# A change to a kernel

A Trainium2 kernel in Tile. Each change is traced through the code before it is run; then its result is given, and at the end why.

## The inputs

From the reference program:

~~~python
D_MODEL = 1024
BATCH = 1
SEQ = 256
DEPTH = 2
DEC_BATCH = 8
DEC_SEQ = 16
PAST_LEN = 512
CHUNK = 64
Q_BLOCK = 128
N_EVEN = (DEPTH + 1) // 2
N_ODD = DEPTH // 2
EPS = 1e-6
SB_HEADS = 8
SB_HEAD_DIM = 64
SB_WIDTH = SB_HEADS * SB_HEAD_DIM
SB_SCALE = 1.0 / math.sqrt(SB_HEAD_DIM)
CONV_DIM = D_MODEL // 2
CONV_W = 3
SGU_CHUNK = 128
SGU_GROUPS = 4
SGU_DIM = D_MODEL // 2
SGU_GROUP_DIM = SGU_DIM // SGU_GROUPS
MLA_HEADS = 8
Q_LORA = 384
KV_LORA = 256
NOPE_DIM = 64
ROPE_DIM = 32
V_DIM = 64
ROPE_THETA = 10000.0
MLA_SCALE = 1.0 / math.sqrt(NOPE_DIM + ROPE_DIM)
D_FF = 4 * D_MODEL
EVEN_SPLITS = (SB_WIDTH, 2 * SB_WIDTH, 3 * SB_WIDTH, 3 * SB_WIDTH + CONV_DIM, 3 * SB_WIDTH + 2 * CONV_DIM)
EVEN_IN = 3 * SB_WIDTH + 3 * CONV_DIM
EVEN_MIX = SB_WIDTH + CONV_DIM
ODD_SPLITS = (SGU_DIM, 2 * SGU_DIM, 2 * SGU_DIM + Q_LORA, 2 * SGU_DIM + Q_LORA + KV_LORA)
ODD_IN = 2 * SGU_DIM + Q_LORA + KV_LORA + ROPE_DIM
ODD_MIX = SGU_DIM + MLA_HEADS * V_DIM
~~~

The reference program's inputs, by name, type and shape:

~~~text
x_prompt: float32 [1, 256, 1024]
x_sample: float32 [8, 16, 1024]
cache_sb_k: float32 [1, 8, 512, 8, 64]
cache_sb_v: float32 [1, 8, 512, 8, 64]
state_conv: float32 [1, 8, 2, 512]
cache_mla_ckv: float32 [1, 8, 512, 256]
cache_mla_kpe: float32 [1, 8, 512, 32]
mix_pre_g: float32 [2, 1024]
mix_post_g: float32 [2, 1024]
ffn_pre_g: float32 [2, 1024]
ffn_post_g: float32 [2, 1024]
even_w_in: float32 [1, 1024, 3072]
even_w_conv: float32 [1, 3, 512]
even_w_out: float32 [1, 1024, 1024]
odd_w_in: float32 [1, 1024, 1696]
sgu_ln_g: float32 [1, 512]
sgu_ln_b: float32 [1, 512]
sgu_w_s: float32 [1, 4, 128, 128]
sgu_b_s: float32 [1, 4, 128]
mla_q_norm_g: float32 [1, 384]
mla_kv_norm_g: float32 [1, 256]
mla_w_uq: float32 [1, 384, 768]
mla_w_uk: float32 [1, 8, 64, 256]
mla_w_uv: float32 [1, 8, 256, 64]
odd_w_out: float32 [1, 1024, 1024]
ffn_w_up: float32 [2, 1024, 4096]
ffn_w_down: float32 [2, 4096, 1024]
~~~

## The kernel

This version passes the check below. Parts that the changes do not touch are left out, as marked.

~~~python
from contextlib import ExitStack, nullcontext
import numpy as np
import concourse.bass as bass
import concourse.tile as tile
from concourse import mybir
from concourse._compat import with_exitstack
F32 = mybir.dt.float32
F32R = mybir.dt.float32r
AF = mybir.ActivationFunctionType
ALU = mybir.AluOpType
AX = mybir.AxisListType
P = 128
D = 1024
KT = D // P
TP, NB, TS = 256, 8, 16
TOK = TP + NB * TS
NT = TOK // P
PAST = 512
EPS = 1e-6
H = 8
NPAIR = H // 2
# ... lines 22 to 25 left out
RING = 2 * KL
# ... lines 27 to 29 left out
def encoder_step_kernel(ctx: ExitStack, tc: tile.TileContext, a):
    nc = tc.nc
    mm, act, vec, pool = nc.tensor.matmul, nc.scalar.activation, nc.vector, nc.gpsimd
    tt, stt = nc.vector.tensor_tensor, nc.vector.scalar_tensor_tensor
    const = ctx.enter_context(tc.tile_pool(name="const", bufs=1))
    res = ctx.enter_context(tc.tile_pool(name="res", bufs=1))
    ring = ctx.enter_context(tc.tile_pool(name="ring", bufs=4))
    wk = ctx.enter_context(tc.tile_pool(name="wk", bufs=1))
    ps = ctx.enter_context(tc.tile_pool(name="ps", bufs=1, space=bass.MemoryType.PSUM))
    def psum(tag):
        return ps.tile([P, 512], F32, name="ps_" + tag, tag=tag, bufs={"mm": 3, "at": 3, "aux": 2}[tag])
# ... lines 41 to 56 left out
    def xs(k):
        return XS["h"][k], XS["l"][k]
# ... lines 59 to 68 left out
    ident = const.tile([P, P], F32, name="ident")
# ... lines 70 to 77 left out
    def split_into(hi, lo, src, eng=vec):
        nc.scalar.copy(hi, src)
        eng.tensor_tensor(out=lo, in0=src, in1=hi.bitcast(F32), op=ALU.subtract)
# ... lines 81 to 84 left out
    def chunk(src, between=None, eng=vec):
        n = src.shape[-1]
        raw, hi, lo = raw_tile(), hi_tile(), ring.tile([P, RING], F32R, name="wlo")
        pieces = len(between) if between else 1
        for i in range(pieces):
            sl = slice(i * n // pieces, (i + 1) * n // pieces)
            nc.sync.dma_start(out=raw[:, sl], in_=src[:, sl])
            split_into(hi[:, sl], lo[:, sl], raw[:, sl], eng)
            if between:
                between[i]()
        return hi, lo
# ... lines 96 to 107 left out
        mm(out, w[0], x_[0], start=start, stop=False)
        mm(out, w[0], x_[1], start=False, stop=False)
        return mm(out, w[1], x_[0], start=False, stop=stop)
    def cut(pair, sl):
        return pair[0][:, sl], pair[1][:, sl]
# ... lines 113 to 115 left out
    def rstd_tokens(t, n):
        pt = psum("aux")
# ... lines 118 to 122 left out
    def rstd_bcast(tiles, n, name, w=pones, after=None):
        pt = psum("aux")
        for j, t in enumerate(tiles):
            with tc.issue_after(after) if after and j == 0 else nullcontext():
                last = mm(pt[:, :TOK], w, t, start=(j == 0), stop=(j == len(tiles) - 1))
        if after:
            keep_warm(last.ins, 12)
        r = wk.tile([P, TOK], F32, name=name, tag="rpost" if name == "rkb" else name)
        rsqrt(r, pt[:, :TOK], n)
        return r
    def square_acc(acc, src, first, order=lambda ins: ins, eng=pool):
# ... lines 134 to 141 left out
    class OutNorm:
        def __init__(self, g_post):
            self.acc = wk.tile([P, TOK], F32, name="acc")
            self.g_post = g_post
            self.last = None
        def put(self, o, m, p_, after):
            if m < KT - 1:
                square_acc(self.acc, p_, m == 0)
            else:
                self.after = after
                self.last = wk.tile([P, TOK], F32, name="sql", tag="t15", bufs=4)
                self.last_square = act(out=self.last, in_=p_, func=AF.Square).ins
            vec.tensor_scalar(out=o[m], in0=p_, scalar1=gain(self.g_post, m), scalar2=None, op0=ALU.mult)
        def rstd(self):
            return rstd_bcast([self.acc, self.last], D, "rpost", after=self.after)
    class Norms:
# ... lines 158 to 174 left out
        def hi(self, k):
            return act(out=xs(k)[0], in_=x[k], func=AF.Copy, scale=gain(self.g_pre, k))
        def lo(self, k):
            h, l = xs(k)
# ... lines 179 to 185 left out
        def add_square(self, k):
            self.last_add = keep(tt(out=self.acc, in0=self.acc, in1=self.sq[k], op=ALU.add)).ins
        def prep(self, c):
            if not self.o:
                for k in (2 * c, 2 * c + 1):
                    if k == 0:
                        vec.tensor_scalar(out=xs(k)[0], in0=x[k], scalar1=gain(self.g_pre, k), scalar2=None, op0=ALU.mult)
                    else:
                        self.hi(k)
                    self.lo(k)
            elif c == 0:
                h, l = xs(0)
# ... lines 198 to 202 left out
                for step in self.ORDER.split():
# ... lines 204 to 208 left out
                    elif step[0] == "h":
                        keep(self.hi(k))
                    elif step[0] == "l":
                        keep(self.lo(k))
# ... lines 213 to 216 left out
        def squares(self):
            self.sq = {}
            order = (1, 2, 3, 4, 5, 6, 7, 0)
            for i, k in enumerate(order):
# ... lines 221 to 225 left out
    def pre_rstd(acc):
        h = wk.tile([P, TOK], F32R, name="acch", tag="t15", bufs=4)
        l = wk.tile([P, TOK], F32R, name="accl", tag="t15", bufs=4)
        split_into(h, l, acc)
        return rstd_bcast([h, l], D, "rb", ponesr)
    later, begun = [], []
    def group(src, order, evac, norm=None, between=None, tags=("mm", "mm", "mm", "at"), fifth=None):
        pss = [psum(t) for t in tags]
        for i, c in enumerate(order):
            with tc.issue_after(norm.last_square) if norm and norm.last_square and i >= 2 else nullcontext():
                w = chunk(src[c], between and between[c])
            if i == 0 and fifth is not None:
                begun.append((psum("at"), chunk(fifth)))
            if norm:
                norm.prep(c)
            for kk in range(2):
                k = 2 * c + kk
                h, l = xs(k)
                first, last = i == 0 and kk == 0, i == KT // 2 - 1 and kk == 1
                ws = [cut(w, slice(kk * 512 + m * P, kk * 512 + (m + 1) * P)) for m in range(4)]
                for w_, p_ in zip(ws, pss):
                    mm(p_[:, :TOK], w_[0], h, start=first, stop=False)
                    mm(p_[:, :TOK], w_[1], h, start=False, stop=False)
                for p_, w_ in begun if first else ():
                    mm(p_[:, :TOK], w_[0][:, :P], h, start=True, stop=False)
                    mm(p_[:, :TOK], w_[1][:, :P], h, start=False, stop=False)
                for w_, p_ in zip(ws, pss):
                    ins = mm(p_[:, :TOK], w_[0], l, start=False, stop=last)
                for p_, w_ in begun if first else ():
                    mm(p_[:, :TOK], w_[0][:, :P], l, start=False, stop=False)
        def leave():
            for m, p_ in enumerate(pss):
                evac(m, p_[:, :TOK], ins.ins)
        wide["n"] = 4
        later.append(leave)
    def dense(src, mts, rhs, nk, evac, eng=vec, tag=None):
        for i, m in enumerate(mts):
            k0 = len(begun)
            if k0:
                p_, w = begun.pop()
                wide["n"] += 1
            else:
                p_ = psum(tag) if tag else psum_dense()
            for c in range(0, nk, KT):
                if not k0:
                    w = chunk(src[i] if nk <= KT else src[i, c // KT], eng=eng)
                for kk in range(k0, min(KT, nk)):
                    k = c + kk
                    ins = mm3(p_[:, :TOK], cut(w, slice(kk * P, (kk + 1) * P)), rhs(k), k == 0, k == nk - 1)
                    if i == 1 and k == nk // 2:
                        with tc.issue_after(ins.ins):
                            while later:
                                later.pop(0)()
            if i == 0 and later:
                later.append(lambda m=m, p_=p_, ins=ins: evac(m, p_[:, :TOK], ins.ins))
            else:
                evac(m, p_[:, :TOK], ins.ins)
    def token_major(src, evac):
        pss = [psum("mm") for _ in range(NT)]
        for c in range(KT // 2):
            w = chunk(src[c])
            for kk in range(2):
                k = 2 * c + kk
                h, l = xs(k)
# ... lines 290 to 301 stand in the diff
            nrm.put(o, m, p_, after)
        group(src[0], order, evac, **kw)
        wide["on"] = True
        dense(src[1], range(4, 8), xs, KT, evac)
        return nrm
    NF = 4 * KT
    LAST = 3
    def turn(k):
        pt = psum("aux")
        for t in range(NT):
            nc.tensor.transpose(out=pt[:, t * P:(t + 1) * P], in_=x[k][:, t * P:(t + 1) * P], identity=ident)
        nc.scalar.copy(x[k], pt[:, :TOK])
    def down_last(hp, hh, hl):
        gb = hp.tile([P, D], F32, name="gb")
        nc.sync.dma_start(out=gb, in_=a["g_last"])
        xt = xall.rearrange("p k (t c) -> p t k c", t=NT)
        pss = [[psum(tag) for tag in ("mm", "at")] for _ in range(NT)]
        def product(t, k, w, halves=range(2)):
            sl = slice(t * P, (t + 1) * P)
            for j in halves:
                out, hi, lo = pss[t][j], w[0][:, j * 512:(j + 1) * 512], w[1][:, j * 512:(j + 1) * 512]
                mm(out, hh[k][:, sl], hi, start=(k == 0), stop=False)
                mm(out, hh[k][:, sl], lo, start=False, stop=False)
                mm(out, hl[k][:, sl], hi, start=False, stop=(k == NF - 1))
        def finish(t):
            ss = wk.tile([P, 2], F32, name="ss", bufs=2)
            parts = []
            for j in range(2):
                act(out=psum("aux"), in_=pss[t][j], func=AF.Square, accum_out=ss[:, j:j + 1])
# ... lines 331 to 333 left out
                for i in range(2):
                    parts.append(wk.tile([P, 256], F32, name="part", tag="t15", bufs=4))
                    tt(out=parts[-1], in0=pss[t][j][:, i * 256:(i + 1) * 256],
# ... lines 337 to 340 left out
            for i, y in enumerate(parts):
# ... lines 342 to 346 left out
        for k in range(NF - LAST):
            w = chunk(a["w_down_last"][k])
            for t in range(NT):
                product(t, k, w)
        ws = [chunk(a["w_down_last"][k]) for k in range(NF - LAST, NF)]
        for t in range(NT):
# ... lines 353 to 356 left out
    def mlp(layer, norm):
# ... lines 358 to 360 left out
        with tc.tile_pool(name=f"mlp{layer}", bufs=1) as hp:
            def up(m, p_, _):
                if not rbs:
                    rbs.append(pre_rstd(norm.acc))
# ... lines 365 to 372 left out
                if layer and m >= NF - KT:
                    turn(m - NF + KT)
            group(a["w_up_r"][layer], range(4), up, norm, fifth=a["w_up"][layer][0])
            dense(a["w_up"][layer], range(4, NF), xs, KT, up)
# ... lines 377 to 380 left out
            o = [wk.tile([P, TOK], F32, name="o0", tag="rqb")]
            o += [res.tile([P, TOK], F32, name=f"o{k}", tag=f"xl{k}") for k in range(1, KT)]
            def down(m, p_, after):
                nrm.put(o, m, p_, after)
            dense(a["w_down"], range(KT), lambda k: (hh[k], hl[k]), NF, down)
# ... lines 386 to 388 left out
    def split_mix(k, src):
        split_into(XS["h"][k], XS["l"][k], src)
    def softplus(hp, z, n, out, order=None, **dims):
# ... lines 392 to 398 left out
    def even_layer(norm):
        rbs = []
        with tc.tile_pool(name="even", bufs=1) as hp:
            o = [hp.tile([P, TOK], F32, name=f"o{k}") for k in range(KT)]
            q, k_ = o[:NPAIR], o[NPAIR:]
            v = [hp.tile([P, 512], F32, name=f"v{t}") for t in range(NT)]
            evacs = []
            def qk(m, p_, _):
# ... lines 407 to 409 left out
                if m < NPAIR:
                    evacs.append(stt(out=q[m], in0=p_, scalar=0.125, in1=rb, op0=ALU.mult, op1=ALU.mult))
                else:
                    tt(out=k_[m - NPAIR], in0=p_, in1=rb, op=ALU.mult)
                    pool.dma_start(out=a["o_sbk"][:, m - NPAIR, :], in_=k_[m - NPAIR])
            def nothing():
                pass
# ... lines 417 to 421 left out
            dense(a["w_k"], range(4, 8), xs, KT, qk)
            rb, r = rbs
            wide["on"] = False
            load("ident", ident)
            masks = []
            with tc.issue_after(evacs[NPAIR - 1].ins):
                vec.tensor_copy(identr, ident)
                for n, w_ in (("sb_mask_new", 512), ("sb_mask", TOK), ("trin", P)):
                    m_ = load(n, hp.tile([P, 512], F32, name="sp_e", bufs=3)[:, :w_])
                    masks.append(hp.tile([P, w_], F32R, name=n, tag="wT" if w_ == 512 else n, bufs=2 if w_ == 512 else 1))
# ... lines 432 to 436 left out
            def vev(t, p_):
                act(out=v[t], in_=p_, func=AF.Copy, scale=r[:, t:t + 1])
                pool.dma_start(out=a["o_sbv"][:, t, :], in_=v[t])
            for _ in token_major(a["w_v"], vev):
                pass
# ... lines 442 to 455 left out
            for h in range(H):
                p, e = h // 2, h % 2
                rows = slice(e * 64, e * 64 + 64)
# ... lines 459 to 511 left out
            products = conv_products()
            def fill(n):
                for _ in zip(range(n), products):
                    pass
            init = hp.tile([P, NB], F32, name="init")
            nones128 = nones.broadcast_to([P, P])
            def new_scores():
# ... lines 519 to 522 left out
                for e in range(2):
                    rows = slice(e * 64, e * 64 + 64)
# ... lines 525 to 529 left out
            def new_sums(zs):
                ws = []
                for e in range(2):
                    fill(5 * e)
                    add_sums(zs[e], spn[:, :, e::2, :].rearrange("p b g i -> p g b i"), 512, True)
                    ws.append(hp.tile([P, 512], F32, name="w", tag="cum", bufs=2))
                    act(out=ws[e], in_=zs[e], func=AF.Exp)
                return ws
            def new_bias():
                sps = hp.tile([P, P], F32, name="sps", tag="pm", bufs=2)
                vec.reduce_sum(sps, spn.rearrange("p b h i -> p (h i) b"), axis=AX.X)
                pi = psum("aux")
                mm(pi[:, :NB], sps, bsel, start=True, stop=True)
                vec.tensor_copy(init, pi[:, :NB])
            def new_values(ws):
                po = psum("aux")
                for e in range(2):
                    rows = slice(e * 64, e * 64 + 64)
                    for p in range(NPAIR):
                        h = 2 * p + e
                        mm(po[rows, p * P:(p + 1) * P], v[2][:, h * 64:h * 64 + 64], ws[e][:, p * P:(p + 1) * P],
                           start=True, stop=True, tile_position=(0, e * 64))
                nc.scalar.copy(att[:, :, TP:], po.rearrange("p (g t) -> p g t", g=NPAIR))
            kcs, vcs = {}, {}
            def load_past(to, name, b):
                to[b] = []
                for c in range(2):
                    to[b].append(hp.tile([P, 2, PAST], F32, name=name, tag="c", bufs=6))
# ... lines 558 to 561 left out
            def past_scores(b):
                kc = kcs.pop(b)
                z = psum("at")
                for p in range(NPAIR):
                    mm(z[32 * p:32 * p + 32, :], qbd[:, p, b, :], kc[p // 2][:, p % 2, :], start=True, stop=True,
                       tile_position=(0, 32 * p))
                load_past(vcs, "sb_v", b)
                return z
            def past_weights(b, z):
                sp = hp.tile([P, 512], F32, name="sp", bufs=2)
                softplus(hp, z, 512, sp)
                w = hp.tile([P, 512], F32, name="cum", bufs=2)
                vec.tensor_tensor_scan(out=w, data0=ones, data1=sp, initial=0.0, op0=ALU.mult, op1=ALU.add)
                tt(out=w, in0=z, in1=w, op=ALU.subtract)
                act(out=w, in_=w, func=AF.Exp, bias=init[:, b:b + 1])
                return w
            def past_turn(w):
                pt = psum("mm")
                for k in range(4):
                    nc.tensor.transpose(out=pt[:, k * P:(k + 1) * P], in_=w[:, k * P:(k + 1) * P], identity=ident)
                wT = hp.tile([P, 512], F32, name="wT", bufs=2)
                nc.scalar.copy(wT, pt)
                return wT
            def past_values(b, wT):
                vc = vcs.pop(b)
                po = psum("aux")
                for k in range(4):
                    for p in range(NPAIR):
# ... lines 590 to 594 left out
            def past_add(b, pm):
                pa = psum("aux")
                mm(pa[:, :64], pm, sel, start=True, stop=True)
                dst = att[:, :, TP + b * 16:TP + (b + 1) * 16]
                tt(out=dst, in0=pa[:, :64].rearrange("p (g i) -> p g i", g=NPAIR), in1=dst, op=ALU.add)
            def prompt_mask():
                z = psum("at")
                mm(z[:, :TOK], identr, masks[1], start=True, stop=False)
                return z
            def prompt_scores(h, z):
                p, e = h // 2, h % 2
                rows = slice(e * 64, e * 64 + 64)
                mm(z[:, 0:256], k_[p][rows, 0:128], q[p][rows, 0:256], start=False, stop=False)
                mm(z[:, 256:384], k_[p][rows, 128:256], q[p][rows, 128:256], start=False, stop=True)
# ... lines 609 to 617 left out
            def prompt_values(p, ws):
                po = psum("aux")
                for t, (cols, src) in enumerate(((slice(0, 256), slice(0, 256)), (slice(128, 256), slice(256, 384)))):
                    for e in range(2):
                        h = 2 * p + e
                        mm(po[e * 64:e * 64 + 64, cols], v[t][:, h * 64:h * 64 + 64], ws[e][:, src], start=(t == 0),
                           stop=(t == 1), tile_position=(0, e * 64))
                nc.scalar.copy(att[:, p, :TP], po[:, :TP])
            with tc.manual_schedule(engines={mybir.EngineType.PE}):
# ... lines 627 to 629 left out
                z0 = past_scores(0)
                load_keys(2)
                fill(30)
                news = new_sums(zs)
                fill(6)
                new_bias()
                z1 = past_scores(1)
                new_values(news)
                past = [past_weights(0, z0), past_weights(1, z1)]
                fill(15)
                ws, pm, prompt = [], None, None
                for i in range(NB):
                    wT = past_turn(past.pop(0))
                    if prompt:
                        ws.append(prompt_sums(*prompt))
# ... lines 645 to 649 left out
                    if i + 2 < NB:
                        past.append(past_weights(i + 2, past_scores(i + 2)))
                    else:
                        fill(14)
# ... lines 654 to 656 left out
                    fill(28 if i + 2 < NB else 14)
                ws.append(prompt_sums(*prompt))
                past_add(NB - 1, pm)
                fill(12)
                prompt_values(NPAIR - 1, ws)
                fill(300)
# ... lines 663 to 669 left out
            for p in range(NPAIR):
                split_mix(p, att[:, p, :])
            nrm = out_proj((a["w_out_e_r"], a["w_out_e"]), o, [2, 3, 0, 1], G_MIX_POST, tags=("at", "mm", "mm", "at"))
            return Norms(nrm, o, G_FFN_PRE)
    def rope(hp, src, dst, rows):
        sw = wk.tile([P, TOK], F32, name="rp_s", tag="t15", bufs=4)
        vec.stream_shuffle(sw[:rows], src, list(range(16, 32)) + list(range(16)))
        tt(out=sw[:rows], in0=sw[:rows], in1=ring_t["sin"][:rows], op=ALU.mult)
        tt(out=dst, in0=src, in1=ring_t["cos"][:rows], op=ALU.mult)
        tt(out=dst, in0=dst, in1=sw[:rows], op=ALU.add)
# ... lines 680 to 686 stand in the diff
                ring_t[n] = load(n, cs[:, i * TOK:(i + 1) * TOK])
            maskr = hp.tile([P, TOK], F32R, name="maskr")
            mask = hp.tile([P, PAST], F32, name="pr", bufs=2)[:, :TOK]
            nc.sync.dma_start(out=mask, in_=a["mla_mask"])
            qc = [hp.tile([P, TOK], F32, name=f"sg{i}") for i in range(3)]
            kv = [hp.tile([P, TOK], F32, name=f"kv{i}") for i in range(2)]
            kpe = hp.tile([P, TOK], F32, name="kpe")
            accq = wk.tile([P, TOK], F32, name="acc")
            acck = wk.tile([P, TOK], F32, name="acck", tag="t15", bufs=4)
            kz = []
            def lat(m, p_, _):
# ... lines 698 to 700 left out
                if m < 3:
                    tt(out=qc[m], in0=p_, in1=rb, op=ALU.mult)
                    square_acc(accq, qc[m], m == 0, eng=vec)
                elif m < 5:
                    tt(out=kv[m - 3], in0=p_, in1=rb, op=ALU.mult)
                    square_acc(acck, kv[m - 3], m == 3, eng=vec)
                else:
                    kz.append(wk.tile([P, TOK], F32, name="kz", tag="t15", bufs=4))
# ... lines 709 to 711 left out
            dense(a["w_lat"], range(4, 6), xs, KT, lat)
# ... lines 713 to 718 left out
            def vev(t, p_):
                act(out=vn[t], in_=p_, func=AF.Copy, scale=r[:, t:t + 1])
            def layer_norm(t):
                st = hp.tile([P, 6], F32, name="bst", bufs=2)
                vec.bn_stats(st, vn[t])
                mv = hp.tile([P, 2], F32, name="bag", bufs=2)
                vec.bn_aggr(mv, st)
                rv = hp.tile([P, 1], F32, name="brv", bufs=2)
                rsqrt(rv, mv[:, 1:2], 1)
                stt(out=vn[t], in0=vn[t], scalar=mv[:, 0:1], in1=lng, op0=ALU.subtract, op1=ALU.mult)
# ... lines 729 to 737 stand in the diff
                qch.append(hp.tile([P, TOK], F32R, name=f"qch{c}", tag=f"att{c}"))
# ... lines 739 to 746 stand in the diff
            for c in range(2):
                stt(out=kv[c], in0=kv[c], scalar=small[:, SM_KVG + c:SM_KVG + c + 1], in1=rkb, op0=ALU.mult,
                    op1=ALU.mult)
                split_into(kvh[c], kvl[c], kv[c][:, :TP], vec)
            rope(hp, kz[0], kpe, P)
            vec.tensor_copy(maskr, mask)
            q8 = [o[h][:, :TP] for h in range(H)]
            k8 = hp.tile([P, NPAIR, 2, TP], F32, name="k8")
            pool.memset(k8[96:128, :, 0, :], 0.0)
            pool.memset(k8[0:32, :, 1, :], 0.0)
            for e, rows in enumerate((slice(64, 96), slice(32, 64))):
                nc.sync.dma_start(out=k8[rows, :, e, :],
                                  in_=kpe[rows, :TP].rearrange("p (g t) -> p g t", g=1).broadcast_to([32, NPAIR, TP]))
            for p in range(NPAIR):
                pool.memset(q8[2 * p][96:128, :], 0.0)
                pool.memset(q8[2 * p + 1][0:32, :], 0.0)
            qn = [o[2 * p][:, TP:] for p in range(NPAIR)]
            qst = hp.tile([96, NB, H, TS], F32R, name="qst")
            def ev(on_vec, out, src):
                if on_vec:
                    vec.tensor_scalar(out=out, in0=src, scalar1=MLA_SCALE, scalar2=None, op0=ALU.mult)
                else:
                    act(out=out, in_=src, func=AF.Copy, scale=MLA_SCALE)
            def qev(m, p_, _):
                if m < NPAIR:
                    for e in range(2):
                        rows = slice(e * 64, e * 64 + 64)
                        ev((m + e) % 2, q8[2 * m + e][rows, :], p_[rows, :TP])
                    ev(m % 2, qn[m], p_[:, TP:])
                else:
# ... lines 777 to 781 left out
                    split_into(qs[:, 0, :], qs[:, 1, :], qp[:, TP:])
                    for j in range(4):
                        h = (m - NPAIR) * 4 + j
                        src = slice(32 * j, 32 * j + 32)
                        for r, copy in enumerate((nc.scalar.copy, vec.tensor_copy)):
                            copy(qst[32 * r:32 * r + 32, :, h, :], qs[src, r, :].rearrange("p (b i) -> p b i", b=NB))
                        dst = slice(32, 64) if h % 2 else slice(64, 96)
                        nc.sync.dma_start(out=q8[h][dst, :], in_=qp[src, :TP])
                    if m == NPAIR + 1:
                        pool.dma_start(out=qst[64:96], in_=qst[0:32])
            def prompt_keys():
                w = chunk(a["w_ukc"], eng=vec)
                for p in range(NPAIR):
                    p_ = psum("at")
                    for c in range(2):
                        mm3(p_[:, :TP], cut(w, slice(c * 512 + p * P, c * 512 + (p + 1) * P)), (kvh[c], kvl[c]), c == 0,
                            c == 1)
                    vec.tensor_copy(k8[0:64, p, 0, :], p_[0:64, :TP])
# ... lines 800 to 810 stand in the diff
                for t in range(2):
                    p_ = psum("at")
                    sl = slice(t * P, (t + 1) * P)
                    for c in range(2):
                        wv = cut(w, slice(c * 512, (c + 1) * 512))
                        mm(p_, kvh[c][:, sl], wv[0], start=(c == 0), stop=False)
                        mm(p_, kvh[c][:, sl], wv[1], start=False, stop=False)
                        mm(p_, kvl[c][:, sl], wv[0], start=False, stop=(c == 1))
                    nc.scalar.copy(vt[t], p_)
            ql = []
            def latent_queries():
                qlh = hp.tile([P, 2, NB, H, TS], F32R, name="qlh")
                qll = hp.tile([P, 2, NB, H, TS], F32R, name="qll")
# ... lines 824 to 850 stand in the diff
            heads = []
            def prompt_scores(h):
                p, e = h // 2, h % 2
                s = psum("at")
                mm(s[:, :TOK], identr, maskr, start=True, stop=False)
                mm(s[:, 0:128], q8[h][:, 0:128], k8[:, p, e, 0:128], start=False, stop=False)
                mm(s[:, 128:384], q8[h][:, 128:256], k8[:, p, e, :], start=False, stop=True)
                nm = hp.tile([P, 2], F32, name="nm", bufs=2)
                sm = hp.tile([P, 2], F32, name="sm", bufs=2)
                pr = hp.tile([P, TOK], F32, name="prp", bufs=2)
                qs = (slice(0, 128), slice(128, 384))
# ... lines 862 to 870 left out
            def prompt_weights(pr):
                pt = psum("aux")
                for i in range(3):
                    nc.tensor.transpose(out=pt[:, i * P:(i + 1) * P], in_=pr[:, i * P:(i + 1) * P], identity=ident)
                pT = hp.tile([P, TOK], F32, name="pTp", bufs=2)
                nc.scalar.copy(pT, pt[:, :TOK])
                heads.append(pT)
            def prompt_values(p):
                po = psum("aux")
                for t, (cols, src) in enumerate(((slice(0, 256), slice(0, 256)), (slice(128, 256), slice(256, 384)))):
                    for h in (2 * p, 2 * p + 1):
                        e = h % 2
                        mm(po[e * 64:e * 64 + 64, cols], vt[t][:, h * 64:h * 64 + 64], heads[h][:, src], start=(t == 0),
                           stop=(t == 1), tile_position=(0, e * 64))
                nc.scalar.copy(att[p][:, :TP], po[:, :TP])
            def rope_keys(b):
                raw, hi = raw_tile()[0:96, :], hi_tile()[0:96, :]
                r3 = raw.rearrange("p (b k) -> p b k", b=2)
                nc.sync.dma_start(out=r3[:, :, :PAST], in_=a["kpeT"][b // 2])
                pool.tensor_copy(out=r3[:, :, PAST:],
                                 in_=kpe[0:96, TP + b * TS:TP + (b + 2) * TS].rearrange("p (b i) -> p b i", b=2))
                nc.scalar.copy(hi, raw)
                tt(out=hi[64:96, :], in0=raw[64:96, :], in1=hi[64:96, :].bitcast(F32), op=ALU.subtract)
                return hi.rearrange("p (b k) -> p b k", b=2)
            kst = []
            def past_scores(b):
                if b % 2 == 0:
                    kst.append(rope_keys(b))
                raw, hi, lo = raw_tile(), hi_tile(), ring.tile([P, RING], F32R, name="wlo")
                r3 = raw.rearrange("p (c k) -> p c k", c=2)
                nc.sync.dma_start(out=r3[:, :, :PAST], in_=a["ckvT"][b])
                new = slice(TP + b * TS, TP + (b + 1) * TS)
                for c in range(2):
                    pool.tensor_copy(out=r3[:, c, PAST:], in_=kv[c][:, new])
                split_into(hi, lo, raw)
                s = (psum("mm"), psum("at"))
                mx = hp.tile([P, 2], F32, name="mx", bufs=2)
                for i in range(2):
                    for c in range(2):
                        ks = slice(c * KL + i * HK, c * KL + (i + 1) * HK)
                        mm(s[i][:, :HK], qlh[:, c, b, :, :], hi[:, ks], start=(c == 0), stop=False)
                        mm(s[i][:, :HK], qlh[:, c, b, :, :], lo[:, ks], start=False, stop=False)
                        mm(s[i][:, :HK], qll[:, c, b, :, :], hi[:, ks], start=False, stop=False)
                    mm(s[i][:, :HK], qst[:, b, :, :], kst[b // 2][:, b % 2, i * HK:(i + 1) * HK], start=False, stop=True)
                    vec.reduce_max(mx[:, i:i + 1], s[i][:, :HK], axis=AX.X)
                nm = hp.tile([P, 1], F32, name="nms", bufs=2)
                vec.reduce_max(nm, mx, axis=AX.X, negate=True)
                sm = hp.tile([P, 3], F32, name="sms", bufs=2)
                pr = hp.tile([P, PAST], F32, name="pr", bufs=2)
                pn = hp.tile([P, P], F32, name="pn", bufs=2)
                pool.memset(pn, 0.0)
                mine = pn[:, b * TS:(b + 1) * TS]
                act(out=pr[:, :HK], in_=s[0][:, :HK], func=AF.Exp, bias=nm, accum_out=sm[:, 0:1])
                act(out=pr[:, HK:], in_=s[1][:, :PAST - HK], func=AF.Exp, bias=nm, accum_out=sm[:, 1:2])
                act(out=mine, in_=s[1][:, PAST - HK:HK], func=AF.Exp, bias=nm, accum_out=sm[:, 2:3])
                rs = hp.tile([P, 1], F32, name="rss", bufs=2)
                vec.reduce_sum(rs, sm, axis=AX.X)
                vec.reciprocal(rs, rs)
                vec.tensor_scalar(out=mine, in0=mine, scalar1=rs, scalar2=None, op0=ALU.mult)
                scaled.append(vec.tensor_scalar(out=pr, in0=pr, scalar1=rs, scalar2=None, op0=ALU.mult).ins)
                return pr, pn
            scaled = []
            def past_weights(pr, pn):
                po = psum("aux")
# ... lines 935 to 941 stand in the diff
                return po, pT
            def past_values(b, po, pT):
                ck = raw_tile()[:, :1024].rearrange("p (k c) -> p k c", k=4)
                nc.sync.dma_start(out=ck, in_=a["ckv"][b])
                for c in range(2):
                    cs = slice(c * P, (c + 1) * P)
                    for k in range(5):
                        mm(po[:, cs], ck[:, k, cs] if k < 4 else kvn[:, cs], pT[:, k, :], start=(k == 0), stop=(k == 4))
# ... lines 950 to 952 left out
            def gate_weights():
                bs = load("b_s", hp.tile([P, 4, P], F32, name="b_s"))
                ws = load("w_s", hp.tile([P, 1024], F32, name="w_s", tag="ln").rearrange("p (a g t) -> p a g t", a=2, g=4))
                keep(pool.affine_select(out=ws, in_=ws, pattern=[[0, 2], [0, 4], [1, P]], compare_op=ALU.is_ge,
                                        fill=0.0, base=0, channel_multiplier=-1))
                wb = ws[:, 1, :, :].rearrange("p g (b i) -> p g b i", b=NB)
                keep(pool.affine_select(out=wb, in_=wb, pattern=[[0, 4], [-TS, NB], [0, TS]], compare_op=ALU.is_ge,
                                        fill=0.0, base=0, channel_multiplier=1))
                gates.extend((ws, bs))
            us = []
            def gate(g):
                ws, bs = gates
                pg = psum("aux")
                for t in range(NT):
                    mm(pg[:, t * P:(t + 1) * P], vn[t][:, g * P:(g + 1) * P], ws[:, t // 2, g, :], start=True, stop=True)
                sg = wk.tile([P, TOK], F32, name="sg_t", tag="t15", bufs=4)
                tt(out=sg[:, :TP].rearrange("p (c t) -> p c t", c=2), in0=pg[:, :TP].rearrange("p (c t) -> p c t", c=2),
                   in1=bs[:, g:g + 1, :].broadcast_to([P, 2, P]), op=ALU.add)
                tt(out=sg[:, TP:].rearrange("p (b i) -> p b i", b=NB),
                   in0=pg[:, TP:TOK].rearrange("p (b i) -> p b i", b=NB),
                   in1=bs[:, g:g + 1, :TS].broadcast_to([P, NB, TS]), op=ALU.add)
                tt(out=us[g], in0=sg, in1=us[g], op=ALU.mult)
            def uev(g, p_, _):
# ... lines 976 to 1007 stand in the diff
            w_uv = load("w_uv", raw_tile()[:, :1024])
            for p in range(NPAIR):
                po = psum("aux")
                for c in range(2):
                    for e in range(2):
                        h = 2 * p + e
                        mm(po[e * 64:e * 64 + 64, :P], w_uv[:, c * 512 + h * 64:c * 512 + h * 64 + 64],
# ... lines 1015 to 1020 stand in the diff
            nrm = out_proj((a["w_out_o_r"], a["w_out_o"]), o, range(4), G_MIX_POST + 1)
            return Norms(nrm, o, G_FFN_PRE + 1)
    warm_up(512, 256)
    norm = Norms(None, None, G_MIX_PRE)
    norm = even_layer(norm)
    norm = mlp(0, norm)
    norm = odd_layer(norm)
# ... lines 1028 to 1034 left out
def _arrays(i):
    f = np.float32
    c = {}
    xt = np.concatenate([i["x_prompt"].reshape(TP, D), i["x_sample"].reshape(NB * TS, D)], 0).T
    c["x"] = xt.reshape(KT, P, TOK).transpose(1, 0, 2)
    gains = np.concatenate([i[n] for n in ("mix_pre_g", "mix_post_g", "ffn_pre_g", "ffn_post_g")], 0)
    c["small"] = np.concatenate([
        gains.reshape(8 * KT, P).T,
# ... lines 1043 to 1055 left out
    c["w_down"] = _lay(i["ffn_w_down"][0]).reshape(KT, P, 4, D).transpose(0, 2, 1, 3)
    c["w_down_last"] = i["ffn_w_down"][1].reshape(4 * KT, P, D)
    c["g_last"] = np.broadcast_to(i["ffn_post_g"][1], (P, D))
    k = i["cache_sb_k"][0][:, ::-1]
    c["sb_kT"] = k.reshape(NB, PAST, NPAIR, P).transpose(0, 3, 2, 1)
# ... lines 1061 to 1068 left out
    c["w_sv"] = _rows(w[:, 512:1024], 2)
    c["w_su"] = _lay(w[:, :512])
# ... lines 1071 to 1073 left out
    c["w_ukn"] = uk.reshape(NPAIR, P, 256).transpose(1, 0, 2).reshape(P, 1024)
# ... lines 1075 to 1088 left out
    c["w_s"] = np.stack([wsT, np.tile(wsT[:TS, :, :TS], (NB, 1, NB))], 1)
    c["ident"] = np.eye(P, dtype=f)
    r = np.arange(P)
    c["trin"] = np.where(r[:, None] >= r[None, :], -1.0, 0.0).astype(f)
    hi, pi = r // TS, r % TS
    cc = np.arange(64)
    c["bsel"] = np.where(r[:, None] // TS == np.arange(NB)[None], -1.0, 0.0).astype(f)
    c["sel"] = ((hi[:, None] // 2 == cc[None] // TS) & (pi[:, None] == cc[None] % TS)).astype(f)
    c["parm"] = (hi[:, None] % 2 == r[None] // 64).astype(f)
    causal = r[:, None] < r[None, :]
    block = causal & (r[:, None] // TS == r[None] // TS)
# ... lines 1100 to 1106 left out
    pos = np.concatenate([np.arange(TP), np.tile(PAST + np.arange(TS), NB)]).astype(f)
# ... lines 1108 to 1113 left out
_OUTS = {"o_y": (NT, P, D), "o_sbk": (P, NPAIR, TOK), "o_sbv": (P, NT, 512), "o_conv": (P, 4, NB + 1, 2),
         "o_ckv": (P, 2, TOK), "o_kpe": (32, TOK), "o_sgu": (P, 512)}
def kernel(**inputs):
# ... lines 1117 to 1135 left out
    out = (y[:TP].reshape(1, TP, D), y[TP:].reshape(NB, TS, D),
           k[:TP].reshape(1, 1, TP, H, 64), v[:TP].reshape(1, 1, TP, H, 64), cv[:1].reshape(1, 1, 2, 512),
           ckv[:TP].reshape(1, 1, TP, 256), kpe[:TP].reshape(1, 1, TP, 32),
           k[TP:].reshape(1, NB, TS, H, 64), v[TP:].reshape(1, NB, TS, H, 64), cv[1:].reshape(1, NB, 2, 512),
           ckv[TP:].reshape(1, NB, TS, 256), kpe[TP:].reshape(1, NB, TS, 32), got["o_sgu"].reshape(1, NB, TS, 512))
    return tuple(np.ascontiguousarray(t) for t in out)
~~~

## The check

Each version is built for the chip and then run in the instruction-level simulator with its race detector on. The run must end, and the outputs must be finite and agree with the reference within bounds. A version can fail by a data race, a semaphore race, a deadlock, NaN or inf, wrong values, a read of memory that it has not written, or a refusal by the build. The simulator fills memory that was never written with NaN and refuses most reads of bytes that still belong to an earlier tile. Tile gives a tile its slot at its first write; tiles of one tag take their slots in the order in which the code first writes them, while other ready work may be reordered; a deadlock over slots is found when the kernel is built.

## Change 1, to the kernel above

~~~diff
--- before.py
+++ after.py
@@ -290,12 +290,11 @@
                 w_ = cut(w, slice(kk * 512, (kk + 1) * 512))
                 for t in range(NT):
                     sl = slice(t * P, (t + 1) * P)
-                    mm(pss[t], h[:, sl], w_[0], start=(k == 0), stop=False)
-                    mm(pss[t], h[:, sl], w_[1], start=False, stop=False)
-                    last = mm(pss[t], l[:, sl], w_[0], start=False, stop=(k == KT - 1))
-                yield last.ins
-        for t in range(NT):
-            evac(t, pss[t])
+                    for j, (x_, y_) in enumerate(((h, w_[0]), (h, w_[1]), (l, w_[0]))):
+                        mm(pss[t], x_[:, sl], y_, start=(k == 0 and j == 0), stop=(k == KT - 1 and j == 2))
+                        if k == KT - 1 and j == 2:
+                            evac(t, pss[t])
+                        yield
     def out_proj(src, o, order, g_post, **kw):
         nrm = OutNorm(g_post)
         def evac(m, p_, after):
@@ -680,7 +679,7 @@
     ring_t = {}
     def odd_layer(norm):
         rbs = []
-        with tc.tile_pool(name="odd", bufs=1) as hp:
+        with tc.tile_pool(name="odd", bufs=1) as hp, ExitStack() as ctx_odd:
             o = [hp.tile([P, TOK], F32, name=f"o{k}") for k in range(KT)]
             cs = hp.tile([P, 1024], F32, name="cs")
             for i, n in enumerate(("cos", "sin")):
@@ -729,9 +728,18 @@
                 stt(out=vn[t], in0=vn[t], scalar=rv, in1=lnb, op0=ALU.mult, op1=ALU.add)
                 if t == NT - 1:
                     pool.dma_start(out=a["o_sgu"], in_=vn[t])
-            spatial = token_major(a["w_sv"], vev)
-            with tc.issue_after(next(spatial)):
-                rqb = rstd_bcast([accq], 384, "rqb")
+            def steps(products):
+                def go(n):
+                    for _ in zip(range(n), products):
+                        pass
+                return go
+            ctx_odd.enter_context(tc.manual_schedule(engines={mybir.EngineType.PE}))
+            spatial = steps(token_major(a["w_sv"], vev))
+            spatial(6)
+            rqb = rstd_bcast([accq], 384, "rqb")
+            spatial(4)
+            rkb = rstd_bcast([acck], 256, "rkb")
+            spatial(11)
             qch, qcl = [], []
             for c in range(3):
                 g = small[:, SM_QG + c:SM_QG + c + 1]
@@ -739,8 +747,6 @@
                 qcl.append(hp.tile([P, TOK], F32R, name=f"qcl{c}", tag=("att3", "sg3", "qx")[c]))
                 stt(out=qc[c], in0=qc[c], scalar=g, in1=rqb, op0=ALU.mult, op1=ALU.mult)
                 split_into(qch[c], qcl[c], qc[c])
-            with tc.issue_after(next(spatial)):
-                rkb = rstd_bcast([acck], 256, "rkb")
             kvs = hp.tile([P, 1024], F32R, name="kvs", tag="qlh")
             kvh = [kvs[:, c * TP:(c + 1) * TP] for c in range(2)]
             kvl = [kvs[:, 512 + c * TP:512 + (c + 1) * TP] for c in range(2)]
@@ -800,11 +806,12 @@
                     nc.scalar.copy(k8[64:128, p, 1, :], p_[64:128, :TP])
             def queries(m0, m1):
                 dense(a["w_uq"][m0:m1], range(m0, m1), lambda k: (qch[k], qcl[k]), 3, qev, vec, "at")
-            p_ = psum("aux")
-            for c in range(2):
-                nc.tensor.transpose(out=p_[:, c * P:(c + 1) * P], in_=kv[c][:, TP:], identity=ident)
             kvn = hp.tile([P, 256], F32, name="kvn")
-            nc.scalar.copy(kvn, p_[:, :256])
+            def new_rows():
+                p_ = psum("aux")
+                for c in range(2):
+                    nc.tensor.transpose(out=p_[:, c * P:(c + 1) * P], in_=kv[c][:, TP:], identity=ident)
+                nc.scalar.copy(kvn, p_[:, :256])
             vt = [hp.tile([P, 512], F32, name=f"vt{t}") for t in range(2)]
             def prompt_latent_values():
                 w = chunk(a["w_uv"], eng=vec)
@@ -824,27 +831,27 @@
                 ql.extend((qlh, qll))
                 w_uk = load("w_ukn", raw_tile()[:, :1024])
                 for p in range(NPAIR):
+                    p_ = psum("at" if p else "aux")
                     for e in range(2):
                         rows = slice(e * 64, e * 64 + 64)
-                        p_ = psum("at")
                         for c in range(2):
-                            mm(p_[:, c * P:(c + 1) * P], w_uk[rows, p * 256 + c * P:p * 256 + (c + 1) * P], qn[p][rows, :],
-                               start=True, stop=True)
-                        src = p_[:, :2 * P].rearrange("p (c b i) -> p c b i", c=2, b=NB)
-                        split_into(qlh[:, :, :, 2 * p + e, :], qll[:, :, :, 2 * p + e, :], src)
-            with tc.issue_after(next(spatial)):
-                queries(NPAIR, 6)
-            with tc.issue_after(next(spatial)):
-                queries(0, 2)
-            with tc.issue_after(next(spatial)):
-                queries(2, NPAIR)
-            with tc.issue_after(next(spatial)):
-                prompt_keys()
-            with tc.issue_after(next(spatial)):
-                prompt_latent_values()
-                latent_queries()
-            for _ in spatial:
-                pass
+                            mm(p_[:, (2 * e + c) * P:(2 * e + c + 1) * P], w_uk[rows, p * 256 + c * P:p * 256 + (c + 1) * P],
+                               qn[p][rows, :], start=True, stop=True)
+                    src = p_.rearrange("p (e q i) -> p e q i", e=2, i=TS)
+                    hi, lo = (t[:, :, :, 2 * p:2 * p + 2, :].rearrange("p c b e i -> p e (c b) i") for t in ql)
+                    split_into(hi, lo, src)
+            queries(NPAIR, 6)
+            new_rows()
+            spatial(9)
+            queries(0, 2)
+            spatial(9)
+            queries(2, NPAIR)
+            spatial(9)
+            prompt_keys()
+            spatial(9)
+            prompt_latent_values()
+            spatial(72)
+            latent_queries()
             qlh, qll = ql
             ol = [hp.tile([P, NB, H, TS], F32, name=f"ol{c}", tag=("ol", "cs")[c]) for c in range(2)]
             att = [hp.tile([P, TOK], F32, name=f"att{p}") for p in range(NPAIR)]
@@ -935,7 +942,7 @@
                 nc.tensor.transpose(out=po[:, 384:], in_=pn, identity=ident)
                 pT = hp.tile([P, 640], F32, name="pT", bufs=2).rearrange("p (k j) -> p k j", k=5)
                 vec.tensor_copy(pT[:, 4, :], po[:, 384:])
-                pt = psum("mm")
+                pt = psum("at")
                 for k in range(4):
                     nc.tensor.transpose(out=pt[:, k * P:(k + 1) * P], in_=pr[:, k * P:(k + 1) * P], identity=ident)
                 nc.scalar.copy(pT[:, :4, :], pt.rearrange("p (k j) -> p k j", k=4))
@@ -976,32 +983,43 @@
                 u = hp.tile([P, TOK], F32, name="sg_u", tag=f"sg{g}")
                 tt(out=u, in0=p_, in1=rb, op=ALU.mult)
                 us.append(u)
-            ln_at, su_at = (1, 2, 4), (0, 3, 4, 5)
-            probs, pprobs = past_scores(0), None
+            def gate_products():
+                for g in range(4):
+                    p_, w = psum("mm"), chunk(a["w_su"][g])
+                    for k in range(KT):
+                        w_, (h, l) = cut(w, slice(k * P, (k + 1) * P)), xs(k)
+                        for j, (x_, y_) in enumerate(((w_[0], h), (w_[0], l), (w_[1], h))):
+                            mm(p_[:, :TOK], x_, y_, start=(k == 0 and j == 0), stop=(k == KT - 1 and j == 2))
+                            if k == KT - 1 and j == 2:
+                                uev(g, p_[:, :TOK], None)
+                            yield
+            fill = steps(gate_products())
+            fill(9)
+            past = [past_scores(0)]
+            fill(6)
+            past.append(past_scores(1))
+            fill(21)
+            pprobs = None
             for i in range(NB + 1):
-                if i in ln_at:
+                if i < 3:
                     with tc.issue_after(scaled[-1]):
-                        layer_norm(ln_at.index(i))
-                if i == 0:
-                    dense(a["w_su"][0:1], [0], xs, KT, uev, tag="aux")
-                if i == 5:
+                        layer_norm(i)
+                if i == 3:
                     gate_weights()
-                nxt = past_scores(i + 1) if i + 1 < NB else None
                 if i < NB:
-                    parts = past_weights(*probs)
-                if i and i in su_at:
-                    g = su_at.index(i)
-                    dense(a["w_su"][g:g + 1], [g], xs, KT, uev)
-                if i >= 5:
-                    gate(i - 5)
+                    parts = past_weights(*past.pop(0))
                 if pprobs is not None:
                     prompt_weights(pprobs)
                 pprobs = prompt_scores(i) if i < NB else None
+                if i >= 5:
+                    gate(i - 5)
                 if i < NB:
                     past_values(i, *parts)
                 if i and i % 2 == 0:
                     prompt_values(i // 2 - 1)
-                probs = nxt
+                if i + 2 < NB:
+                    past.append(past_scores(i + 2))
+                fill(10 if i < 2 else 8)
             pool.dma_start(out=a["o_kpe"], in_=kpe[0:32, :])
             for c in range(2):
                 pool.dma_start(out=a["o_ckv"][:, c, :], in_=kv[c])
@@ -1015,6 +1033,7 @@
                            ol[c][:, :, h, :], start=(c == 0), stop=(c == 1),
                            tile_position=(0, e * 64))
                 nc.scalar.copy(att[p][:, TP:], po[:, :P])
+            ctx_odd.close()
             new_xs()
             for k in range(KT):
                 split_mix(k, us[k] if k < 4 else att[k - 4])
~~~

### Trace

1. The diff, hunk by hunk.
- `token_major`: yields after every matmul; `evac(t, pss[t])` moves to right after tile t's last matmul. Tag "mm", 3 slots.
- `odd_layer` gains `ExitStack` `ctx_odd`.
- `steps`, a PE `manual_schedule`, `spatial(6)`, `rqb`, `spatial(4)`, `rkb`, `spatial(11)`; `rkb` moves ahead of the `qc` loop. Tags "aux", "rqb", "rpost".
- The `kvn` transposes become `new_rows()`, called after `queries(NPAIR, 6)`.
- `latent_queries`: one PSUM tile per `p` ("aux" for p=0, else "at") holds both `e`; one `split_into` per `p`. The calls are interleaved with `spatial`.
- `past_weights`: `pt` moves from "mm" to "at".
- `gate_products` on "mm" and the ring; `past_scores` runs two ahead; `ln_at` and `su_at` go.
- `ctx_odd.close()` before `new_xs()`.

2. `token_major` counts. 4 chunks × 2 `kk` × 3 tiles × 3 products = 72 yields. `zip(range(n), products)` draws from `range` first, so `go(n)` consumes exactly n. Running totals: 6, 10, 21, 30, 39, 48, 57, then `spatial(72)` drains the last 15. `start` is set at k=0, j=0 and `stop` at k=7, j=2. The evacuations precede yields 66, 69 and 72, all inside `spatial(72)`. The even layer's `for _ in token_major(...)` drains fully as well. Each `pss[t]` gets its 24 products.

3. Do the three open "mm" groups starve anything before `spatial(72)`? `rstd_bcast` and `new_rows` take "aux"; `queries` passes `"at"`; `prompt_keys` and `prompt_latent_values` take `psum("at")`. None asks for "mm". The "aux" tiles are read out at once by `rsqrt` and `nc.scalar.copy(kvn, ...)`.

4. Ring slots (`bufs=4`) while a `w_sv` chunk is open. A chunk spans 18 yields: chunk 0 covers 1-18, chunk 1 19-36, chunk 2 37-54, chunk 3 55-72. In "wlo" order: chunk 1 is taken at 19; `queries(NPAIR, 6)` takes 2, `queries(0, 2)` at 30 takes 2 more. That fourth allocation after chunk 1 can be met only by a freed slot: live are chunk 1 plus three query chunks, and the first query chunk's matmuls were issued earlier on PE, so its slot frees without waiting on yields 31-36. Chunk 2 sees 2 + 1 allocations (`queries(2, NPAIR)`, `prompt_keys`), chunk 3 sees 1. If slots come from a free pool this completes; the definitions of `raw_tile` and `hi_tile` are left out.

5. `kvn`. The tile is made before `new_rows`, written there from `kv[c][:, TP:]` after the `stt` scaling of `kv[c]`, and first read in `past_values(0)`. `rkb` now precedes that `stt` by more code and reads `acck`, written in `lat`. Written before read.

6. `latent_queries`, shapes. Columns `(2*e + c)*P` give blocks 0, 128, 256, 384: all 512 columns are written. `src` is [128, 2, 16, 16]. `t[:, :, :, 2p:2p+2, :]` has strides c 1024, b 128, e 16, i 1; `(c b)` merges since 8 × 128 = 1024. Output column (e, c, b, i) lands at head `2p+e`, as before. Every matmul is `start=True, stop=True` on its own columns, so clearing the bits loses nothing.

7. `latent_queries`, bank. `rows = slice(e * 64, e * 64 + 64)` slices both operands: `w_uk[rows, ...]` and `qn[p][rows, :]`. For e=0 they start at partition 0, for e=1 at partition 64, K=64 each. The Trainium skill, "TensorE: Matmul & The Clock Gate", says the row of the tile position comes from the operands' start partition and that matmuls in distinct row groups run concurrently. So e=0 and e=1 are different row tiles. The output is `p_[:, ...]`, partitions 0-127, all four quadrants, for both.

8. Before the change `p_ = psum("at")` stood inside `for e`, one tile and so one bank per row tile. Now `p_ = psum("at" if p else "aux")` stands above `for e`. For p=0 the PE stream is: (e0,c0) columns 0-127, (e0,c1) 128-255, (e1,c0) 256-383, (e1,c1) 384-511, all in one 2 KiB bank. The neighbours (e0,c1) and (e1,c0) are row tiles 0 and 64 writing the same bank and quadrants.

9. Does anything order them? The removed `split_into` per `e` read a separate tile, and nothing now lies between the two. All four read `w_uk` from one load and one `qn[p]`, so no data wait falls between them; their output columns are disjoint. `manual_schedule` fixes issue order only. Between two TensorE instructions Tile gives queue order alone, which does not suffice across row tiles. The Trainium skill, "PSUM — Partial Sum Buffer", states that different row tiles may not access one bank at the same time, that software must synchronise them, and that such writes into one bank and quadrant raise a collision at 4 or more fp32 columns; these are 128 wide. This is a PSUM bank conflict, first at p=0 in the "aux" tile, again at p=1, 2, 3 in "at".

10. `gate_products` counts. 24 yields per g, 96 in all. `fill`: 9 + 6 + 21 = 36; loop: 10, 10 gives 56 after i=1; then 64, 72, 80, 88, 96 after i=6. `uev(0)` at 24, `uev(1)` at 48 (i=1), `uev(2)` at 72 (i=3), `uev(3)` at 96 (i=6). `gate(0)` runs at i=5 through `gate(3)` at i=8, each after its `us[g]`. `gate_weights` at i=3 and `layer_norm(0..2)` at i=0..2 precede i=5; `scaled[-1]` exists from `past_scores(0)`.

11. Slots in the loop. "mm": one gate group open, plus `s[0]` of `past_scores`, released by its Exp; at most 3. Does `pr` (`bufs=2`) hold? `past_scores(0)` and `(1)` fill both; `past_scores(i+2)` comes after `past_weights(i)` in the same trip, whose transposes free `pr` and `pn`. `mask` shares tag "pr" and is freed by `vec.tensor_copy(maskr, mask)`. "at": `pt`, `prompt_scores`' `s` and `s[1]` each empty without later PE work. "aux" (2): `po` stays until `past_values(i)`, while `prompt_weights` and `gate` use the other slot in turn.

12. The `hi_tile` ring in the loop: the `kst` tile lives from `past_scores(b)` to `(b+1)`, a gate chunk stays open, and `past_scores` takes one more: 3 to 4 of 4 live. The tags are left out, so a slot deadlock is neither shown nor excluded.

13. Weighing. Steps 2-6, 10 and 11 close on counts. Steps 4 and 12 leave a possible build-time deadlock resting on unseen lines. Step 9 is present on every schedule: back-to-back row tiles 0 and 64 into one bank with no wait. The forecast is a data race, a PSUM bank conflict in `latent_queries` at p=0.

Verdict before the run: it fails with a data race (chance of passing: 10 in 100).

### Result

The version failed with a data race.

~~~text
PsumBankConflict: PSUM bank conflict (core 0): PE WRITE(ps_aux_5095) and the earlier PE WRITE(ps_aux_5095) both use PSUM bank 1, partitions 0-31, and nothing orders them: the earlier instruction is PE instruction #2921 and engine PE is only synchronized with PE instructions through #2877. PSUM collision: two Tensor Engine matmuls from different row tiles (stationary operands at SBUF partitions 0 and 64, tiling mode 64x128) write the same PSUM bank quadrant (partitions 0-127 and 0-127) without ordering. The PE array runs different row tiles of one tiling mode concurrently; on trn2 this is NRT error 1004 (PSUM_COLLISION) at 4 or more fp32 columns per matmul and silently wrong sums at 1-2 columns.
Prior Instruction I-5097 :  PE Matmult out=[dt.float32@ps_aux_5095_set+128:[[512, 128], [1, 128]]] in=[dt.float32@o0_4404_set+256:[[384, 64], [1, 128]], dt.float32@raw_5093_set+128:[[1056, 64], [1, 128]]] start_tensor_calc=True stop_tensor_calc=True tile_size=(64, 128) tile_position=(0, 0) 
Current Instruction I-5098 :  PE Matmult out=[dt.float32@ps_aux_5095_set+256:[[512, 128], [1, 128]]] in=[dt.float32@o0_4404_set+24832:[[384, 64], [1, 128]], dt.float32@raw_5093_set+67584:[[1056, 64], [1, 128]]] start_tensor_calc=True stop_tensor_calc=True tile_size=(64, 128) tile_position=(64, 0) 
~~~

## Trying a fix

Step 9 found it. The writes at `ps_aux_5095_set+128` and `+256` are (e=0, c=1) and (e=1, c=0) of p=0, at tile positions (0, 0) and (64, 0). Each bank needs a single `e`; pairing two `p` per tile keeps the wide split.

~~~diff
--- before.py
+++ after.py
@@ -831,13 +831,15 @@
                 ql.extend((qlh, qll))
                 w_uk = load("w_ukn", raw_tile()[:, :1024])
-                for p in range(NPAIR):
-                    p_ = psum("at" if p else "aux")
-                    for e in range(2):
-                        rows = slice(e * 64, e * 64 + 64)
+                for n in range(NPAIR):
+                    g, e = n // 2, n % 2
+                    p_ = psum("at" if n else "aux")
+                    rows = slice(e * 64, e * 64 + 64)
+                    for j in range(2):
+                        p = 2 * g + j
                         for c in range(2):
-                            mm(p_[:, (2 * e + c) * P:(2 * e + c + 1) * P], w_uk[rows, p * 256 + c * P:p * 256 + (c + 1) * P],
+                            mm(p_[:, (2 * j + c) * P:(2 * j + c + 1) * P], w_uk[rows, p * 256 + c * P:p * 256 + (c + 1) * P],
                                qn[p][rows, :], start=True, stop=True)
-                    src = p_.rearrange("p (e q i) -> p e q i", e=2, i=TS)
-                    hi, lo = (t[:, :, :, 2 * p:2 * p + 2, :].rearrange("p c b e i -> p e (c b) i") for t in ql)
+                    src = p_.rearrange("p (j q i) -> p j q i", j=2, i=TS)
+                    hi, lo = (t[:, :, :, 4 * g + e:4 * g + 4:2, :].rearrange("p c b j i -> p j (c b) i") for t in ql)
                     split_into(hi, lo, src)
             queries(NPAIR, 6)
~~~

Each live bank now takes one row tile only, and reuse of a slot waits for its `split_into`. Four tiles of 512 columns and four splits remain. The stepped slice picks heads 4g+e and 4g+e+2, which are 2p+e for the two `p`, and (c b) still merges. The main risk is a later fault that the first one hid, such as the unseen ring tags of step 12; the build already completed, which weighs against a slot deadlock. Chance of passing: 82 in 100.

The patched version passed the check.

The pass confirms that one row tile per bank removes the conflict, and that nothing behind it fails the check; the patched version was not run on a chip. The patch cures the fault. It keeps four tiles of 512 columns and four wide splits, and gives up one part of the change: a tile no longer holds both `e` of one `p`, so the first split waits for two values of `p`.

## Why change 1 failed

The deciding rule comes from the Trainium skill, "PSUM — Partial Sum Buffer": different row tiles may not access one bank at the same time, and disjoint columns do not help. Before the change these matmuls were protected by `p_ = psum("at")` inside `for e`, one tile per row tile. A chip would be harmed too: the same page reports error 1004 for such writes at these widths (not run on a chip).

The trace in hindsight. Steps 7 to 9 decided it and hold. Steps 4 and 12 rested on the left-out `raw_tile` and `hi_tile` definitions. The first result already settles their doubt: the version was built and ran in the simulator, so the build found no slot deadlock. Step 9's repeat of the conflict at p=1, 2, 3 in "at" was not run, since the check stopped at p=0; the patched version removes it there too. Steps 10 and 11 cover mostly code after the stop; the patched version keeps that code unchanged and passes, which supports them.

To carry over. When a change merges PSUM tiles so that several matmuls share one bank, check the start partition of each matmul's operands: matmuls of one tiling mode from different row tiles (here partitions 0 and 64) that write the same quadrants need separate banks, or a wait or an explicit drain between them, even on disjoint columns.
